# A change to a kernel

A Trainium2 kernel in Tile for eight cores. Each change is traced through the code before it is run; then its result is given, and at the end why.

## The inputs

From the reference program:

~~~python
D_MODEL = 1024
BATCH = 1
SEQ = 256
DEPTH = 2
ATTN_HEAD_DIM = 64
ATTN_GROUPS = ((128, 1), (512, 4), (2048, 16))
ATTN_HEADS_PER_GROUP = 4
ATTN_HEADS = ATTN_HEADS_PER_GROUP * len(ATTN_GROUPS)
ATTN_WIDTH = ATTN_HEADS * ATTN_HEAD_DIM
ATTN_OUT_WIDTH = ATTN_HEADS_PER_GROUP * ATTN_HEAD_DIM
BAND_BLOCK = 128
CONV_WIDTH = 3 * D_MODEL // 4
CONV_K = 3
HGRN_HEAD_DIM = 128
HGRN_WIDTH = 3 * D_MODEL // 4
HGRN_HEADS = HGRN_WIDTH // HGRN_HEAD_DIM
HGRN_CHUNK = 64
LB_FLOOR = 1e-30
N_BRANCHES = 3
SPLIT_SIZES = (ATTN_WIDTH,) * 3 + (CONV_WIDTH,) * 3 + (HGRN_WIDTH,) * 4 + (D_MODEL,) * N_BRANCHES
IN_COLS = sum(SPLIT_SIZES)
D_FF_DENSE = 2816
N_EXPERTS = 8
TOP_K = 2
D_FF_EXPERT = 3584
N_DENSE = (DEPTH + 1) // 2
N_MOE = DEPTH // 2
RMS_EPS = 1e-6
NEG_BIG = -1e30
kernel_name = "hybrid_dilated_attn_shortconv_hgrn2_moe"
_drawn_inputs = setup_float32
def setup_float32(seed: int = 0) -> dict:
    key = jax.random.key(0)
    ks = jax.random.split(key, 22)
    f32 = jnp.float32
    def nrm(k, shape, fan_in):
        return jax.random.normal(k, shape, f32) * (fan_in ** -0.5)
    def gain(k, shape):
        return 1.0 + 0.1 * jax.random.normal(k, shape, f32)
    return {
        "x": jax.random.normal(ks[0], (BATCH, SEQ, D_MODEL), f32),
        "attn_norm": gain(ks[1], (DEPTH, D_MODEL)),
        "ffn_norm": gain(ks[2], (DEPTH, D_MODEL)),
        "w_in": nrm(ks[3], (DEPTH, D_MODEL, IN_COLS), D_MODEL),
        "q_norm": gain(ks[4], (DEPTH, ATTN_HEAD_DIM)),
        "k_norm": gain(ks[5], (DEPTH, ATTN_HEAD_DIM)),
        "conv_w": nrm(ks[6], (DEPTH, CONV_K, CONV_WIDTH), CONV_K),
        "hgrn_lower_bounds": 0.5 * jax.random.normal(ks[7], (DEPTH, HGRN_WIDTH), f32),
        "hgrn_out_norm": gain(ks[8], (DEPTH, HGRN_HEAD_DIM)),
        "w_proj_a": nrm(ks[9], (DEPTH, ATTN_OUT_WIDTH, D_MODEL), ATTN_OUT_WIDTH),
        "w_proj_b": nrm(ks[10], (DEPTH, CONV_WIDTH, D_MODEL), CONV_WIDTH),
        "w_proj_c": nrm(ks[11], (DEPTH, HGRN_WIDTH, D_MODEL), HGRN_WIDTH),
        "w_out": nrm(ks[12], (DEPTH, D_MODEL, D_MODEL), D_MODEL),
        "dense_w1": nrm(ks[13], (N_DENSE, D_MODEL, D_FF_DENSE), D_MODEL),
        "dense_w3": nrm(ks[14], (N_DENSE, D_MODEL, D_FF_DENSE), D_MODEL),
        "dense_w2": nrm(ks[15], (N_DENSE, D_FF_DENSE, D_MODEL), D_FF_DENSE),
        "router_w": nrm(ks[16], (N_MOE, D_MODEL, N_EXPERTS), D_MODEL),
        "moe_w1": nrm(ks[17], (N_MOE, N_EXPERTS, D_MODEL, D_FF_EXPERT), D_MODEL),
        "moe_w3": nrm(ks[18], (N_MOE, N_EXPERTS, D_MODEL, D_FF_EXPERT), D_MODEL),
        "moe_w2": nrm(ks[19], (N_MOE, N_EXPERTS, D_FF_EXPERT, D_MODEL), D_FF_EXPERT),
    }
def setup_float32(seed=0):
    import zlib
    import numpy as np
    out = dict(_drawn_inputs(seed))
    spreads = {}
    factors = {'k_norm': 2.928, 'hgrn_lower_bounds': 3.389}
    for name, (base, spread) in spreads.items():
        noise = np.random.default_rng([zlib.crc32(name.encode()), seed]).standard_normal(out[name].shape)
        drawn = base * np.exp(spread * noise) if base else spread * noise
        out[name] = __import__('jax').numpy.asarray(drawn.astype(out[name].dtype))
    for name, factor in factors.items():
        out[name] = (out[name] * factor).astype(out[name].dtype)
    return out
def setup_inputs():
    return {k: jnp.asarray(v).astype(jnp.bfloat16) for k, v in setup_float32(0).items()}
~~~

## The kernel

This version passes the check below. Parts that the changes do not touch are left out, as marked.

~~~python
import numpy as np
import ml_dtypes
import concourse.bass as bass
from concourse import mybir
BF = mybir.dt.bfloat16
F32 = mybir.dt.float32
I32 = mybir.dt.int32
F16 = mybir.dt.float16
ALU = mybir.AluOpType
ACT = mybir.ActivationFunctionType
AX = mybir.AxisListType
EPS = 1e-6
LEVELS = (64, 32, 16, 8, 4, 2, 1)
CAP = 96
MOE_BUFS = 7
AHEAD = 1200 << 10
LN_SHIFT = float(2.0 ** 40)
BIG = 43.0
LN_OFF = float(40.0 * np.log(2.0))
GROUP = [list(range(8))]
AXES = ("core_a", "core_b", "hbm")
def input_shard_spec():
# ... lines 23 to 34 left out
def _hgrn_constants():
    p = np.arange(128)[:, None]
    c = np.arange(128)[None, :]
    m, mask = [], []
    for h in LEVELS:
        r = c // (2 * h) * 2 * h + h - 1
        m.append(np.where(c <= r, (p > c) & (p <= r), (p > r) & (p <= c)))
        blk = np.repeat(np.arange(128 // (2 * h)), h)
        mask.append((p // (2 * h) == blk) & (p % (2 * h) < h))
    iota = np.tile(np.arange(3 * CAP), (128, 1))
    return (
        np.concatenate(m + [p > c, p <= c, iota], axis=1).astype(np.float16),
        np.concatenate([np.eye(128), p < c] + mask, axis=1).astype(np.float32),
    )
def _attention_bias():
    t = np.arange(256)[:, None]
    s = np.arange(256)[None, :]
    out = []
    for window, d in ((128, 1), (512, 4), (2048, 16)):
        ok = (s <= t) & ((t - s) % d == 0) & ((t - s) // d <= window // d)
        out.append(np.where(ok, 0.0, -1e30))
    b = np.stack(out, axis=1).astype(np.float32)
    return b.reshape(2, 128, 768)
def kernel(tc, ins, outs):
    nc = tc.nc
# ... lines 60 to 66 left out
    with es:
        ent = es.enter_context
        cst = ent(tc.sbuf_pool(name="cst", bufs=1))
        wts = ent(tc.sbuf_pool(name="wts", bufs=1))
        moe = ent(tc.sbuf_pool(name="moe", bufs=MOE_BUFS))
        wk = ent(tc.sbuf_pool(name="wk", bufs=1))
        psh = ent(tc.psum_pool(name="psh", bufs=3))
        psa = ent(tc.psum_pool(name="psa", bufs=3))
        psc = ent(tc.psum_pool(name="psc", bufs=2))
        def bank(chain="h", dt=F32):
            pool = {"h": psh, "a": psa, "c": psc}[chain]
            n = 512 if dt == F32 else 1024
            return pool.tile([128, n], dt, name="b" + chain, tag="b" + chain)
        mm = nc.tensor.matmul
        V, S, P = nc.vector, nc.scalar, nc.gpsimd
        def after(inst, earlier):
            tc.add_manual_dep(inst.ins, earlier.ins.name, mybir.DependencyInfo(mybir.DependencyClass.NoSync, mybir.DependencyReason.DATA), reason="order")
            return inst
        xin = wk.tile([128, 2, 1024], BF, name="xin", tag="t0")
        xv = ins["x"][0].rearrange("(a p) f -> p a f", p=128)
        for a in range(2):
            nc.sync.dma_start(out=xin[:, a, :], in_=xv[:, a, :])
        pid = nc.sync.partition_id()
        head = pid % 6
        slot = pid // 2
        qhalf = pid % 2
        vpid = nc.vector.partition_id()
        small = ent(nc.allow_non_contiguous_dma(reason="small parameter vectors"))
        bulk = []
        def load(out, in_):
            d = nc.sync.dma_start(out=out, in_=in_)
            n = 2 * int(np.prod(out.shape))
            if out.shape[-1] < 256:
                n *= 2
            if bulk:
                after(d, bulk[-1][0])
            behind = n
            for earlier, m in reversed(bulk):
                behind += m
                if behind > AHEAD:
                    tc.add_manual_dep(d.ins, earlier.ins.name, mybir.DependencyInfo(mybir.DependencyClass.Sync, mybir.DependencyReason.DATA), reason="pace")
                    break
            bulk.append((d, n))
            return d
        def halves(out, in_):
            n = out.shape[1] // 2
            load(out[:, 0:n], in_[:, 0:n])
            load(out[:, n:], in_[:, n:])
        W = {}
        def load_proj(l):
            w = ins["w_in"][l].rearrange("(k p) f -> p k f", p=128)
            hg = wts.tile([128, 8, 4, 128], BF, name="w_hg", tag="w_hg")
            for j in range(3):
                halves(hg[:, :, j, :], w[:, :, bass.ds(4608 + j * 768 + head * 128, 128)])
            if l == 0:
                load(hf[:, 0:1152], c_f16[:, 0:1152])
            at = wts.tile([128, 8, 3, 3, 64], BF, name="w_at", tag="w_at")
            for j in (1, 2, 0):
                for g in range(3):
                    load(at[:, :, j, g, :], w[:, :, bass.ds(j * 768 + g * 256 + slot * 64, 64)])
            if l == 0:
                for i in range(2):
                    load(cw_b[:, 3 * i:3 * i + 3], ins["conv_w"][i].rearrange("j c -> c j")[bass.ds(pid * 96, 96), :])
                load(hb[:, 128:704], c_b16[:, 128:704])
                load(abias[:], c_bias[:, :, :].rearrange("h t s -> (h t) s")[bass.ds(qhalf * 128, 128), :])
            cv = wts.tile([128, 8, 3, 96], BF, name="w_cv", tag="w_cv")
            for j in range(3):
                load(cv[:, :, j, :], w[:, :, bass.ds(2304 + j * 768 + pid * 96, 96)])
            halves(hg[:, :, 3, :], w[:, :, bass.ds(6912 + head * 128, 128)])
            W[l] = (hg, at, cv)
        def load_gates(l):
            w = ins["w_in"][l].rearrange("(k p) f -> p k f", p=128)
            gt = wts.tile([128, 8, 3, 128], BF, name="w_gt", tag="w_gt")
            for j in range(3):
                halves(gt[:, :, j, :], w[:, :, bass.ds(7680 + j * 1024 + pid * 128, 128)])
            W[l] += (gt,)
        def load_merge(l):
            wpa = wts.tile([64, 4, 128], BF, name="wpa", tag="wpa")
            load(wpa[:], ins["w_proj_a"][l].rearrange("(h e) f -> e h f", e=64))
            wpb = wts.tile([128, 6, 128], BF, name="wpb", tag="wpb")
            load(wpb[:].rearrange("p k f -> p (k f)"), ins["w_proj_b"][l].rearrange("(p k) f -> p (k f)", k=6))
            wpc = wts.tile([128, 6, 128], BF, name="wpc", tag="wpc")
            load(wpc[:], ins["w_proj_c"][l].rearrange("(k p) f -> p k f", p=128))
            wo = wts.tile([128, 8, 128], BF, name="wo", tag="wo")
            load(wo[:].rearrange("p k f -> p (k f)"), ins["w_out"][l].rearrange("(p k) f -> p (k f)", k=8))
            W[l] += (wpa, wpb, wpc, wo)
        ones = cst.tile([128, 128], BF, name="ones")
        nc.vector.memset(ones[:], 1.0)
        ones4 = cst.tile([128, 512], BF, name="ones4")
        nc.vector.memset(ones4[:], 1.0)
        def warm(n, src=None, chain="c"):
            b = bank(chain)
            src = ones[:] if src is None else src
            for _ in range(n):
                mm(b[:, 0:256], src, ones4[0:src.shape[0], 0:256], start=True, stop=True, skip_group_check=True)
        warm(18)
        hb = cst.tile([128, hb_np.shape[1]], BF, name="hb")
        ident, trib, MASK = hb[:, 0:128], hb[:, 128:256], hb[:, 256:704]
        hf = cst.tile([128, hf_np.shape[1]], F16, name="hf")
        M_KQ, M_GT, M_LE, iota = hf[:, 0:896], hf[:, 896:1024], hf[:, 1024:1152], hf[:, 1152:1152 + 3 * CAP]
        gr = cst.tile([32, 128], BF, name="gr")
        nc.scalar.dma_start(out=gr[0:16, :], in_=ins["attn_norm"].rearrange("l (k p) -> (l k) p", p=128))
        nc.scalar.dma_start(out=gr[16:32, :], in_=ins["ffn_norm"].rearrange("l (k p) -> (l k) p", p=128))
        nc.scalar.dma_start(out=hb[:, 0:128], in_=c_b16[:, 0:128])
        S.preload_act_table_set("natural_log_exp_and_others")
        og_b = cst.tile([128, 2], BF, name="og_b")
        qkg = cst.tile([64, 4], BF, name="qkg")
        for l in range(2):
            nc.gpsimd.dma_start(out=qkg[:, l:l + 1], in_=ins["q_norm"][l].rearrange("(p o) -> p o", o=1))
            nc.gpsimd.dma_start(out=qkg[:, 2 + l:3 + l], in_=ins["k_norm"][l].rearrange("(p o) -> p o", o=1))
            nc.gpsimd.dma_start(out=og_b[:, l:l + 1], in_=ins["hgrn_out_norm"][l].rearrange("(p o) -> p o", o=1))
        abias = cst.tile([128, 768], BF, name="abias")
        cw_b = cst.tile([96, 6], BF, name="cw_b")
        load_proj(0)
        lbb = cst.tile([128, 2, 128], BF, name="lbb")
        for l in range(2):
            load(lbb[:, l, :], ins["hgrn_lower_bounds"][l:l + 1, bass.ds(head * 128, 128)].broadcast_to([128, 128]))
        gf = cst.tile([128, 4, 8], F32, name="gf")
        tb = bank("c", BF)
        nc.tensor.transpose(tb[:, 0:32], gr[:], ident[0:32, 0:32])
        V.tensor_copy(gf[:].rearrange("p l k -> p (l k)"), tb[:, 0:32])
        gown = cst.tile([128, 4], F32, name="gown")
        qks = cst.tile([64, 2], F32, name="qks")
        nc.vector.scalar_tensor_tensor(out=qks[:], in0=qkg[:, 0:2], scalar=0.125, in1=qkg[:, 2:4], op0=ALU.mult, op1=ALU.mult)
        ogn = cst.tile([128, 2], F32, name="ogn")
        V.tensor_scalar(out=ogn[:], in0=og_b[:], scalar1=-1.0, scalar2=None, op0=ALU.mult)
        cw = cst.tile([96, 6], F32, name="cw")
        nc.vector.tensor_copy(cw[:], cw_b[:])
        taps = cst.tile([96, 6, 96], BF, name="taps")
        def diagonals(l):
            for j in range(3 * l, 3 * l + 3):
                P.tensor_scalar(out=taps[:, j, :], in0=ident[0:96, 0:96], scalar1=cw[:, j:j + 1], scalar2=None, op0=ALU.mult)
        diagonals(0)
        eps_t = cst.tile([128, 1], F32, name="eps_t")
        nc.vector.memset(eps_t[:], EPS)
        onesf = cst.tile([128, 128], F32, name="onesf")
        P.memset(onesf[:], 1.0)
        identf = cst.tile([128, 128], F32, name="identf")
        P.tensor_copy(identf[:], ident)
        def softplus(out, in_):
            S.activation(out=out, in_=in_, func=ACT.Exp)
            return S.activation(out=out, in_=out, func=ACT.Ln, bias=1.0)
        def sigmoid_neg(out, in_):
            V.tensor_scalar(out=out, in0=in_, scalar1=BIG, scalar2=None, op0=ALU.min)
            softplus(out, out)
            return S.activation(out=out, in_=out, func=ACT.Exp, scale=-1.0)
        def flat(n, name):
            return moe.tile([128, n], BF, name=name, tag=name[:4])
        def load_dense():
            w1 = flat(4096, "mw13_1")[:, 0:2816].rearrange("p (k f) -> p k f", k=8)
            w3 = flat(4096, "mw13_2")[:, 0:2816].rearrange("p (k f) -> p k f", k=8)
            halves(w1, ins["dense_w1"][0].rearrange("(k p) f -> p k f", p=128))
            halves(w3, ins["dense_w3"][0].rearrange("(k p) f -> p k f", p=128))
            w2 = [flat(2048, "mw2x_1").rearrange("p (k f) -> p k f", k=2), flat(2048, "mw2x_2")]
            halves(w2[0], ins["dense_w2"][0][0:256, :].rearrange("(k p) f -> p k f", p=128))
            load(w2[1][0:96, 0:1024], ins["dense_w2"][0][256:352, :])
            W["dense"] = (w1, w3, [w2[0][:, 0, :], w2[0][:, 1, :], w2[1][:, 0:1024]])
        rwo = cst.tile([128, 8], BF, name="rwo")
        zeros = cst.tile([128, 128], BF, name="zeros")
        P.memset(zeros[:], 0.0)
        G = 14
        def load_moe(g, start=None, tiles=None):
            put = start or (lambda out, in_: halves(out, in_))
            w13, w2 = tiles or (flat(4096, "mw13"), flat(2048, "mw2x"))
            w13 = w13[:, 0:4096].rearrange("p (c k f) -> p c k f", c=2, k=8)
            w2 = w2[:, 0:2048].rearrange("p (k f) -> p k f", k=2)
            cs = bass.ds(256 * g, 256)
            put(out=w13[:, 0], in_=ins["moe_w1"][0, 0].rearrange("(k p) f -> p k f", p=128)[:, :, cs])
            put(out=w13[:, 1], in_=ins["moe_w3"][0, 0].rearrange("(k p) f -> p k f", p=128)[:, :, cs])
            put(out=w2, in_=ins["moe_w2"][0, 0][cs, :].rearrange("(k p) f -> p k f", p=128))
            return w13[:, 0], w13[:, 1], w2
        @contextlib.contextmanager
        def exchanges(dsts):
            with tc.collective(replica_groups=GROUP, shared_outs=[d[:] for d in dsts], sems=len(dsts)) as cc:
                sems, incs = list(cc.sems), {}
                def start(i, src, **how):
                    incs[i] = cc.remote_dma_broadcast_einops(dsts[i][:], src, remote_sem=sems[i], **(how or {"repeat": "R p f -> S p R f"}))
                def land(i):
                    cc.wait_inc(sems[i], incs[i], acquire=[dsts[i][:]])
                def send(i, src, **how):
                    start(i, src, **how)
                    land(i)
                yield start, land, send, cc.rebase
        load_merge(0)
        load_gates(0)
        load(hf[:, 1152:], c_f16[:, 1152:])
        load_dense()
        ss = wk.tile([128, 2], F32, name="ss", tag="ss")
        for a in range(2):
            junk = wk.tile([128, 1024], BF, name="junk", tag="ec")
            S.activation(out=junk[:], in_=xin[:, a, :], func=ACT.Square, accum_out=ss[:, a:a + 1])
        xg = wk.tile([128, 8, 256], BF, name="xg", tag="xg", bufs=2)
        tbs = [bank("h", BF), bank("a", BF)]
        for a in range(2):
# ... lines 261 to 263 left out
        for k in range(8):
            src = tbs[k // 4][:, (k % 4) * 256:(k % 4) * 256 + 256]
            if k % 2:
                S.activation(out=xg[:, k, 0:256], in_=src, func=ACT.Copy, scale=gf[:, 0, k:k + 1])
            else:
                V.tensor_scalar(out=xg[:, k, 0:256], in0=src, scalar1=gf[:, 0, k:k + 1], scalar2=None, op0=ALU.mult)
        xsb = wk.tile([128, 2, 128], BF, name="xsb", tag="xb")
        V.tensor_copy(xsb[:], xin[:, :, bass.ds(vpid * 128, 128)])
        V.tensor_copy(gown[:], gf[:, :, bass.ds(vpid, 1)].rearrange("p l o -> p (l o)"))
        xs = wk.tile([128, 256], F32, name="xs", tag="xs", bufs=2)
        def own_slice():
            b = bank("c", BF)
            for a in range(2):
                nc.tensor.transpose(b[:, a * 128:a * 128 + 128], xsb[:, a, :], ident)
            V.tensor_copy(xs[:], b[:, 0:256])
            return xs, times_gain(xs, 2)
        def rms(ss):
            r = wk.tile([128, 2], F32, name="rcol", tag="rcol")
            S.activation(out=r[:], in_=ss[:], func=ACT.Ln, scale=1.0 / 1024, bias=eps_t[:])
            S.activation(out=r[:], in_=r[:], func=ACT.Exp, scale=-0.5)
            return r
        def gathered(st):
            ss = wk.tile([128, 2], F32, name="ss", tag="ss")
            V.tensor_reduce(out=ss[:], in_=st[:].rearrange("p r (h a) -> p a r h", a=2), axis=AX.XY, op=ALU.add)
            return rms(ss)
        def spread(rcol, on=None):
            dr = wk.tile([128, 2, 128], F32, name="dr", tag="dr")
            rb = bank("c")
            for a in range(2):
                (on or P).tensor_scalar(out=dr[:, a, :], in0=ident, scalar1=rcol[:, a:a + 1], scalar2=None, op0=ALU.mult)
                mm(rb[:, a * 128:a * 128 + 128], onesf[:], dr[:, a, :], start=True, stop=True, skip_group_check=True)
            rrow = wk.tile([128, 256], F32, name="rrow", tag="rrow")
            S.activation(out=rrow[:], in_=rb[:, 0:256], func=ACT.Copy)
            return rrow[:]
        def mixer(l, xg, xs, rcol, gi):
            hg, at, cv, wpa, wpb, wpc, wo, gt = W[l]
            sig = wk.tile([128, 2, 256], F32, name="sig", tag="sig")
            sf = wk.tile([128, 2, 256], F32, name="sf", tag="sf")
            qs = wk.tile([128, 2, 128], BF, name="qs", tag="qs")
            vv = wk.tile([128, 2, 128], BF, name="vv", tag="vv")
            pbs = []
            for a in range(2):
                pb = bank("h")
                for k in range(8):
                    mm(pb[:, 0:384], xg[:, k, a * 128:a * 128 + 128], hg[:, k, 0:3, :], start=k == 0, stop=k == 7)
                pbs.append(pb)
            if l == 0:
                warm(16)
            rneg = wk.tile([128, 2], F32, name="rneg", tag="rneg")
            V.tensor_scalar(out=rneg[:], in0=rcol[:], scalar1=-1.0, scalar2=None, op0=ALU.mult)
            rkv = wk.tile([128, 3, 1], F32, name="rkv", tag="rkv")
            V.tensor_copy(rkv[:, 0:2, 0], rcol[:])
            V.tensor_copy(rkv[:, 2, :], rcol[:, bass.ds(vqh, 1)])
            apb = []
            for a in range(3):
                pb = bank("a")
                for k in range(8):
                    if a < 2:
                        mm(pb[:, 0:384], xg[:, k, a * 128:a * 128 + 128], at[:, k, 1:3, :, :], start=k == 0, stop=k == 7)
                    else:
                        mm(pb[:, 0:192], xg[:, k, bass.ds(tqh * 128, 128)], at[:, k, 0, :, :], start=k == 0, stop=k == 7)
                apb.append(pb)
# ... lines 326 to 333 left out
            lh = wk.tile([128, 2, 128], F16, name="lh", tag="lh")
# ... lines 335 to 341 left out
            kb = wk.tile([128, 2, 128], BF, name="kb", tag="kb")
            V.tensor_scalar(out=kb[:], in0=f, scalar1=-1.0, scalar2=1.0, op0=ALU.mult, op1=ALU.add)
            rrow = spread(rcol)
            r2 = wk.tile([96, 256], F32, name="r2", tag="dr")
            P.tensor_tensor(out=r2[:], in0=rrow[0:96], in1=rrow[0:96], op=ALU.mult)
            r2row = r2[:]
            def gate(n, lo, lhs):
                pb = bank("c")
                for j in range(n):
# ... lines 351 to 367 left out
            gm = wk.tile([128, 256], F32, name="gm", tag="gm")
            sg = wk.tile([128, 4, 256], F32, name="sg", tag="sg")
            def hgrn_gate():
                gate(1, 0, lambda j: hg[:, :, 3, :])
                P.tensor_tensor(out=gm[:], in0=gm[:], in1=sg[:, 0, :], op=ALU.mult)
            if l:
                hgrn_gate()
            va = wk.tile([128, 2, 3, 64], BF, name="va", tag="va")
            sqa = wk.tile([128, 3, 3, 64], F32, name="sqa", tag="sqa")
            rq = wk.tile([128, 3, 3], F32, name="rq", tag="rq")
# ... lines 378 to 387 left out
            nrm = wk.tile([128, 9, 64], BF, name="nrm", tag="nrm")
            for a, pb in enumerate(apb):
                V.tensor_tensor(out=nrm[:, a * 3:a * 3 + 3, :], in0=pb[:, 0:192].rearrange("p (g e) -> p g e", g=3), in1=rq[:, a, :].unsqueeze(2).broadcast_to([128, 3, 64]), op=ALU.mult)
            kT = wk.tile([64, 3, 2, 128], BF, name="kT", tag="kT")
            qT = wk.tile([64, 3, 128], BF, name="qT", tag="qT")
# ... lines 393 to 403 left out
            mx = wk.tile([128, 2], F32, name="mx", tag="mx")
# ... lines 405 to 413 left out
            nmax = wk.tile([128, 1], F32, name="nmax", tag="nmax")
            V.tensor_scalar(out=nmax[:], in0=mx[:, 0:1], scalar1=mx[:, 1:2], scalar2=-1.0, op0=ALU.max, op1=ALU.mult)
            pr = wk.tile([128, 768], BF, name="pr", tag="pr")
            dd = wk.tile([128, 2], F32, name="dd", tag="dd")
# ... lines 418 to 420 left out
            den = wk.tile([128, 1], F32, name="den", tag="den")
            V.tensor_tensor(out=den[:], in0=dd[:, 0:1], in1=dd[:, 1:2], op=ALU.add)
            V.reciprocal(out=den[:], in_=den[:])
            dg = wk.tile([128, 128], BF, name="dg", tag="dg")
            V.tensor_scalar(out=dg[:], in0=ident, scalar1=den[:], scalar2=None, op0=ALU.mult)
            pT = wk.tile([128, 768], BF, name="pT", tag="pT")
            for lo, hi in ((0, 4), (4, 6)):
# ... lines 428 to 430 left out
                if lo == 0:
                    S.activation(out=pT[:, 0:512], in_=pt[:], func=ACT.Copy)
                else:
                    S.activation(out=pT[:, 512:768], in_=pt[:, 0:256], func=ACT.Copy)
            ob = bank("a")
            for j in range(6):
                mm(ob[0:64, 0:128], va[:, j % 2, j // 2, :], pT[:, j * 128:j * 128 + 128], start=j == 0, stop=j == 5)
            ma = wk.tile([64, 128], BF, name="ma", tag="ma")
# ... lines 439 to 441 left out
            QE = wk.tile([128, 2, 7, 128], BF, name="QE", tag="QE")
            KE = wk.tile([128, 2, 7, 128], BF, name="KE", tag="KE")
            kqT = wk.tile([128, 2, 2, 128], BF, name="kqT", tag="kqT")
            lT = wk.tile([128, 2, 128], BF, name="lT", tag="lT")
            for a in range(2):
                E = wk.tile([128, 8, 128], BF, name="E", tag="E", bufs=2)
                for part in range(2):
                    d = bank("h")
                    n = 512 if part == 0 else 384
                    mm(d[:, 0:n], lh[:, a, :], M_KQ[:, part * 512:part * 512 + n], start=True, stop=True, skip_group_check=True)
                    if part:
                        mm(d[:, 384:512], lh[:, a, :], M_LE if a else M_GT, start=True, stop=True, skip_group_check=True)
                    S.activation(out=E[:, part * 4:part * 4 + 4, :].rearrange("p j t -> p (j t)"), in_=d[:], func=ACT.Exp, scale=-1.0)
                g3 = bank("h")
                mm(g3[:, 0:128], kb[:, a, :], ident, start=True, stop=True, skip_group_check=True)
                mm(g3[:, 128:256], qs[:, a, :], ident, start=True, stop=True, skip_group_check=True)
                S.activation(out=kqT[:, a, :, :].rearrange("p c t -> p (c t)"), in_=g3[:, 0:256], func=ACT.Copy)
                V.tensor_tensor(out=KE[:, a, :, :], in0=E[:, 0:7, :], in1=kqT[:, a, 0:1, :].broadcast_to([128, 7, 128]), op=ALU.mult)
                V.tensor_tensor(out=QE[:, a, :, :], in0=E[:, 0:7, :], in1=kqT[:, a, 1:2, :].broadcast_to([128, 7, 128]), op=ALU.mult)
                P.tensor_tensor(out=lT[:, a, :], in0=kqT[:, a, a, :], in1=E[:, 7, :], op=ALU.mult)
            sc = wk.tile([128, 2, 576], BF, name="sc", tag="sc")
            scL = wk.tile([128, 128], BF, name="scL", tag="scL")
            for a in range(2):
# ... lines 465 to 471 left out
                if a == 1:
                    mm(s2[:, 128:256], lT[:, 0, :], lT[:, 1, :], start=True, stop=True, skip_group_check=True)
                    S.activation(out=scL[:], in_=s2[:, 128:256], func=ACT.Copy)
            oT = bank()
            for a in range(2):
# ... lines 477 to 483 left out
            sqo = wk.tile([128, 256], BF, name="sqo", tag="sqo")
            S.activation(out=sqo[:], in_=oT[:, 0:256], func=ACT.Square)
            so = bank("h")
            mm(so[:, 0:256], ones[:], sqo[:], start=True, stop=True)
            rn = wk.tile([128, 256], F32, name="rn", tag="rn")
            S.activation(out=rn[:], in_=so[:, 0:256], func=ACT.Ln, scale=1.0 / 128, bias=eps_t[:])
            S.activation(out=rn[:], in_=rn[:], func=ACT.Exp, scale=-0.5)
            V.scalar_tensor_tensor(out=rn[:], in0=oT[:, 0:256], scalar=ogn[:, l:l + 1], in1=rn[:], op0=ALU.mult, op1=ALU.mult)
            mc = wk.tile([128, 256], BF, name="mc", tag="mc")
            V.tensor_tensor(out=mc[:], in0=gm[:], in1=rn[:], op=ALU.mult)
            c1, c2 = bank("c"), bank("c")
            for j, o in ((0, c1[0:96, 0:256]), (2, c1[0:96, 256:512]), (1, c2[0:96, 0:256])):
                for k in range(8):
                    mm(o, cv[:, k, j, :], xg[:, k, 0:256], start=k == 0, stop=k == 7, skip_group_check=True)
            xb = wk.tile([96, 2, 256], F32, name="xbb", tag="xc")
            S.activation(out=xb[:, 0, :], in_=c1[0:96, 0:256], func=ACT.Copy)
            S.activation(out=xb[:, 1, :], in_=c2[0:96, 0:256], func=ACT.Copy)
            P.tensor_tensor(out=xb[:, 0, :], in0=xb[:, 0, :], in1=r2row, op=ALU.mult)
            P.tensor_tensor(out=xb[:, 1, :], in0=xb[:, 1, :], in1=rrow[0:96], op=ALU.mult)
            u = wk.tile([96, 258], BF, name="uc", tag="u")
            P.memset(u[:, 0:2], 0.0)
            V.tensor_tensor(out=u[:, 2:258], in0=c1[0:96, 256:512], in1=xb[:, 0, :], op=ALU.mult)
            for j in range(3):
                mm(c2[0:96, 256:512], taps[:, 3 * l + j, :], u[:, 2 - j:258 - j], start=j == 0, stop=j == 2, skip_group_check=True)
            mb = wk.tile([96, 256], BF, name="mb", tag="mb")
            V.tensor_tensor(out=mb[:], in0=c2[0:96, 256:512], in1=xb[:, 1, :], op=ALU.mult)
            if l:
                load_more(0)
            eb = wk.tile([128, 6, 256], BF, name="eb", tag="eb")
            ec = wk.tile([128, 8, 256], BF, name="ec", tag="ec")
            ea = wk.tile([64, 8, 128], BF, name="ea", tag="ea")
            em = wk.tile([128, 8, 256], BF, name="em", tag="t0")
            xn = slices_of_x(36 if l else 4)
            with exchanges([eb, ea, ec, em, *xn]) as (start, land, send, _):
                start(0, mb[:], repeat="R (p j) t -> S (R p) j t", sizes={"j": 6})
                start(1, ma[:])
                start(2, mc[:])
                for n in range(3):
                    land(n)
                return merge(l, xg, xs, gi, rrow, gate, sg, eb, ea, ec, em, xn, start, land, send)
        def merge(l, xg, xs, gi, rrow, gate, sg, eb, ea, ec, em, xn, start, land, send):
            hg, at, cv, wpa, wpb, wpc, wo, gt = W[l]
            gate(2, 1, lambda j: gt[:, :, j, :])
            gate(1, 3, lambda j: gt[:, :, 2, :])
            if l:
                load_more(1)
            warm(12)
            if l == 0:
                xs = own_slice()
            mg = wk.tile([128, 3, 256], F32, name="mg", tag="xc")
            def branch(i, pairs):
                y = bank("ahc"[i])
                for n, (w, e) in enumerate(pairs):
                    mm(y[:, 0:256], w, e, start=n == 0, stop=n == len(pairs) - 1)
                V.tensor_tensor(out=mg[:, i, :], in0=y[:, 0:256], in1=sg[:, 1 + i, :], op=ALU.mult)
            branch(1, [(wpb[:, r, :], eb[:, r, :]) for r in range(6)])
            branch(0, [(wpa[:, h, :], ea[:, 2 * h:2 * h + 2, :].rearrange("p r t -> p (r t)")) for h in range(4)])
            warm(6)
            V.tensor_tensor(out=mg[:, 0, :], in0=mg[:, 0, :], in1=mg[:, 1, :], op=ALU.add)
            branch(2, [(wpc[:, r, :], ec[:, r, :]) for r in range(6)])
            mgb = wk.tile([128, 256], BF, name="mgb", tag="mgb")
            V.tensor_tensor(out=mgb[:], in0=mg[:, 0, :], in1=mg[:, 2, :], op=ALU.add)
            send(3, mgb[:], repeat="R (p j) t -> S (R p) j t", sizes={"j": 8})
            warm(16, mgb[:, 0:128])
            xd = bank("c")
            for r in range(8):
                mm(xd[:, 0:256], wo[:, r, :], em[:, r, :], start=r == 0, stop=r == 7)
            return residual(xs, xd[:, 0:256], gi, xn, lambda i, xb: start(4 + i, xb), lambda i: land(4 + i), l == 1)
        marks = []
        def slices_of_x(n):
            return wk.tile([128, 8, 256], BF, name="xg", tag="xg", bufs=2), wk.tile([128, 8, n], BF, name="st", tag="st")
        def residual(xs, delta, gi, dst, start, land, route=False):
            xg, st = dst
            xb = wk.tile([128, 256], BF, name="xb", tag="xb")
            gained = V.scalar_tensor_tensor(out=xb[:], in0=delta, scalar=gown[:, gi:gi + 1], in1=xs[1][:], op0=ALU.mult, op1=ALU.add)
            xn = wk.tile([128, 256], F32, name="xs", tag="xs", bufs=2)
            marks.append(after(V.tensor_tensor(out=xn[:], in0=delta, in1=xs[0][:], op=ALU.add), gained))
            warm(5)
            if route:
                xt = wk.tile([128, 256], BF, name="xt", tag="mgb")
                tb = bank("a", BF)
                for a in range(2):
                    nc.tensor.transpose(tb[:, a * 128:a * 128 + 128], xb[:, a * 128:a * 128 + 128], ident)
                V.tensor_copy(xt[:], tb[:, 0:256])
            else:
                start(0, xb[:])
            sq = wk.tile([128, 256], BF, name="sq", tag="sqo")
            S.activation(out=sq[:], in_=xn[:], func=ACT.Square)
            n = 18 if route else 2
            sb = bank("a")
            for a in range(2):
                cols = slice(a * 128, a * 128 + 128)
                if route:
                    mm(sb[:, 2 + 8 * a:10 + 8 * a], xb[:, cols], rwo[:], start=True, stop=True, skip_group_check=True)
                mm(sb[:, a:a + 1], sq[:, cols], ones[:, 0:1], start=True, stop=True, skip_group_check=True)
            so = wk.tile([128, 2 * n], BF, name="so", tag="so")
            V.tensor_copy(so[:, 0:n], sb[:, 0:n])
            V.tensor_tensor(out=so[:, n:], in0=sb[:, 0:n], in1=so[:, 0:n], op=ALU.subtract)
            start(1, so[:])
            if route:
                start(0, xt[:])
                land(1)
                return xg, xn, st, lambda: land(0)
            land(0)
            land(1)
            warm(16, xb[:, 128:256])
            return xg, (xn, times_gain(xn, gi + 2 if gi < 2 else gi - 1)), gathered(st)
        def times_gain(xn, gi):
            x = wk.tile([128, 256], F32, name="xsg", tag="xsg")
            P.tensor_scalar(out=x[:], in0=xn[:], scalar1=gown[:, gi:gi + 1], scalar2=None, op0=ALU.mult)
            return x
        def dense(xg, xs, rcol, gi):
            ey = wk.tile([128, 8, 256], BF, name="ey", tag="ec")
            xn = slices_of_x(4)
            with exchanges([ey, *xn]) as (start, land, send, _):
                return dense_body(xg, xs, rcol, gi, ey, xn, start, land, send)
        def dense_body(xg, xs, rcol, gi, ey, xn, start, land, send):
            w1, w3, w2 = W["dense"]
            rrow = spread(rcol, V)
            act = wk.tile([128, 3, 256], BF, name="act", tag="pr")
            for j in range(3):
                n = 128 if j < 2 else 96
                pb = bank("c" if j == 1 else "h")
                for c, w in ((0, w1), (1, w3)):
                    for k in range(8):
                        mm(pb[0:n, c * 256:c * 256 + 256], w[:, k, j * 128:j * 128 + n], xg[:, k, 0:256], start=k == 0, stop=k == 7, skip_group_check=True)
                h = wk.tile([128, 2, 256], F32, name="h13", tag="E", bufs=2)
# ... lines 611 to 613 left out
            my = wk.tile([128, 8, 256], BF, name="my", tag="sg")
            after(S.preload_act_table_set("natural_log_exp_and_others"), silu)
            for c in range(4):
                pb = bank("hahc"[c])
                for d in range(2):
                    for j in range(3):
                        n = 128 if j < 2 else 96
                        dd = c * 2 + d
                        mm(pb[:, d * 256:d * 256 + 256], w2[j][0:n, dd * 128:dd * 128 + 128], act[0:n, j, :], start=j == 0, stop=j == 2, skip_group_check=True)
                dst = my[:, c * 2:c * 2 + 2, :].rearrange("p d t -> p (d t)")
                if c % 2 == 0:
                    V.tensor_copy(dst, pb[:])
                else:
                    S.activation(out=dst, in_=pb[:], func=ACT.Copy)
            send(0, my[:], rearrange="R p S f -> S p R f")
            warm(14, my[:, 7, 0:128])
            xd = bank("c")
            for r in range(8):
                mm(xd[:, 0:256], ident, ey[:, r, :], start=r == 0, stop=r == 7)
            return residual(xs, xd[:, 0:256], gi, xn, lambda i, xb: start(1 + i, xb), lambda i: land(1 + i))
        vqh = vpid % 2
        tqh = nc.tensor.partition_id() % 2
        state = mixer(0, xg, None, rms(ss), 2)
        state = dense(*state, 1)
        load_proj(1)
        load(rwo[:], ins["router_w"][0][bass.ds(pid * 128, 128), :])
        mw = [load_moe(g) for g in range(3)]
        load_merge(1)
        load_gates(1)
        mw += [load_moe(g) for g in range(3, MOE_BUFS)]
        def load_more(part):
            def over(tag, n):
                return wts.tile([128, n], BF, name=tag + "_m", tag=tag)
            if part == 0:
                mw.append(load_moe(MOE_BUFS, tiles=(over("w_hg", 4096), over("w_cv", 2304))))
                return
            mw.append(load_moe(MOE_BUFS + 1, tiles=(over("w_at", 4608), over("w_gt", 3072))))
            mw.extend(load_moe(g) for g in range(MOE_BUFS + 2, G))
        lbv = cst.tile([128, 128], F32, name="lbv")
        oml = cst.tile([128, 128], F32, name="oml")
        after(V.tensor_tensor(out=lbv[:], in0=lbb[:, 0, :], in1=lbb[:, 1, :], op=ALU.subtract), marks[-1])
        diagonals(1)
        sigmoid_neg(lbv[:], lbv[:])
        V.tensor_scalar(out=oml[:], in0=lbv[:], scalar1=-1.0, scalar2=1.0, op0=ALU.mult, op1=ALU.add)
        V.tensor_scalar(out=lbv[:], in0=lbv[:], scalar1=1e-30, scalar2=None, op0=ALU.max)
        xg, xs, st, land_x = mixer(1, *state, 3)
        def cleared(chain, stop=False):
            y = [bank(chain), bank(chain)]
            for b in y:
                mm(b[:, :], zeros[:], ones4[:], start=True, stop=stop, skip_group_check=True)
            return y
        yt = cleared("c")
        warm(12, chain="a")
        ls = wk.tile([128, 18], F32, name="ls")
        V.tensor_reduce(out=ls[:], in_=st[:].rearrange("p r (h c) -> p c r h", h=2), axis=AX.XY, op=ALU.add)
        lo = ls[:, 2:18].rearrange("p (a e) -> p a e", a=2)
        rcol = rms(ls[:, 0:2])
        top = wk.tile([128, 2, 8], F32, name="top")
        for a in range(2):
            V.max(out=top[:, a, :], in_=lo[:, a, :])
        selb = wk.tile([128, 2, 8], BF, name="selb")
        V.tensor_tensor(out=selb[:], in0=lo, in1=top[:, :, 1:2].broadcast_to([128, 2, 8]), op=ALU.is_ge)
        pb = bank("h")
# ... lines 677 to 681 left out
        own = wk.tile([128, 2, 2, 1], F32, name="own")
        V.tensor_tensor(out=own[:, 1], in0=selb[:, :, bass.ds(vpid, 1)], in1=rcol[:].unsqueeze(2), op=ALU.mult)
        pos = wk.tile([128, 3, 8], F32, name="pos")
        V.tensor_copy(pos[:].rearrange("p a e -> p (a e)"), pb[:, 0:24])
        V.tensor_copy(own[:, 0], pos[:, 0:2, bass.ds(vpid, 1)])
        def dispatch(places):
            pm = wk.tile([128, 2, CAP], BF, name="pm", tag="pm")
            for a in range(2):
                V.tensor_scalar(out=pm[:, a, :], in0=places, scalar1=own[:, 0, a, :], scalar2=own[:, 1, a, :], op0=ALU.is_equal, op1=ALU.mult)
            hgT = wk.tile([128, 8, CAP], BF, name="hgT", tag="pT")
            for c in range(2):
                b = bank("h")
                for d in range(4):
                    for a in range(2):
                        dd = c * 4 + d
                        mm(b[:, d * CAP:d * CAP + CAP], xg[:, dd, a * 128:a * 128 + 128], pm[:, a, :], start=a == 0, stop=a == 1, skip_group_check=True)
                dst = hgT[:, c * 4:c * 4 + 4, :].rearrange("p d t -> p (d t)")
                if c:
                    S.activation(out=dst, in_=b[:, 0:4 * CAP], func=ACT.Copy)
                else:
                    done = V.tensor_copy(dst, b[:, 0:4 * CAP])
            return hgT, done
        def hidden(hgT, w1, w3):
            hb = bank("h")
            for c, w in ((0, w1), (1, w3)):
                for j in range(2):
                    o = hb[:, (2 * c + j) * CAP:(2 * c + j) * CAP + CAP]
                    for k in range(8):
                        mm(o, w[:, k, j * 128:j * 128 + 128], hgT[:, k, :], start=k == 0, stop=k == 7, skip_group_check=True)
            si = wk.tile([128, 2 * CAP], F32, name="si", tag="si", bufs=2)
            S.activation(out=si[:], in_=hb[:, 0:2 * CAP], func=ACT.Silu)
            act = wk.tile([128, 2, CAP], BF, name="ea_act", tag="ea_act", bufs=3)
            V.tensor_tensor(out=act[:].rearrange("p j t -> p (j t)"), in0=hb[:, 2 * CAP:4 * CAP], in1=si[:], op=ALU.mult)
            return act
        def second(yo, act, w2, last=False):
            for j in range(2):
                for c in range(2):
                    mm(yo[c][0:CAP, :], act[:, j, :], w2[:, j, c * 512:c * 512 + 512], start=False, stop=last and j == 1, skip_group_check=True)
        def second_t(yt, act, w2, last=False):
            for j in range(2):
                for d in range(8):
                    mm(yt[d // 4][:, d % 4 * CAP:d % 4 * CAP + CAP], w2[:, j, d * 128:d * 128 + 128], act[:, j, :], start=False, stop=last and j == 1 and d % 4 == 3, skip_group_check=True)
        def slots_out(yo):
            yb = wk.tile([CAP, 1024], BF, name="yb", tag="u")
            V.tensor_copy(yb[:, 0:512], yo[0][0:CAP, :])
            S.activation(out=yb[:, 512:1024], in_=yo[1][0:CAP, :], func=ACT.Copy)
            return yb
        def first_pass(between):
            acts = []
            for g in range(G):
# ... lines 732 to 734 left out
                if g == G - 1:
                    ytb = wk.tile([128, 8, CAP], BF, name="ytb", tag="kT")
# ... lines 737 to 747 left out
        ex = wk.tile([128, 2, 9], F32, name="ex")
        V.tensor_tensor(out=ex[:, :, 0:8], in0=lo, in1=top[:, :, 0:1].broadcast_to([128, 2, 8]), op=ALU.subtract)
        V.tensor_tensor(out=ex[:, :, 8:9], in0=top[:, :, 1:2], in1=top[:, :, 0:1], op=ALU.subtract)
        V.tensor_tensor(out=ex[:], in0=ex[:], in1=rcol[:].unsqueeze(2).broadcast_to([128, 2, 9]), op=ALU.mult)
        last_exp = S.activation(out=ex[:], in_=ex[:], func=ACT.Exp)
        after(S.preload_act_table_set("silu_and_others"), last_exp)
        dn = wk.tile([128, 2, 1], F32, name="dn")
        V.tensor_scalar(out=dn[:], in0=ex[:, :, 8:9], scalar1=1.0, scalar2=None, op0=ALU.add)
        V.reciprocal(out=dn[:], in_=dn[:])
        comb = wk.tile([128, 2, 8], F32, name="comb")
        V.tensor_tensor(out=comb[:], in0=ex[:, :, 0:8], in1=selb[:], op=ALU.mult)
        V.tensor_tensor(out=comb[:], in0=comb[:], in1=dn[:].broadcast_to([128, 2, 8]), op=ALU.mult)
        cmax = wk.tile([1, 1], F32, name="cmax")
        V.tensor_reduce(out=cmax[:], in_=pos[0:1, 2, :], axis=AX.X, op=ALU.max)
        cnt = wk.tile([1, 1], I32, name="cnt")
        V.tensor_copy(cnt[:], cmax[:])
        pgT = wk.tile([CAP, 8, 256], BF, name="pgT", tag="sg")
        def gated(e2):
            tb = bank("a", BF)
            for e in (e2, e2 + 1):
                pg = wk.tile([128, 2, CAP], BF, name="pg", tag="pg", bufs=2)
                for a in range(2):
                    place = V.tensor_scalar(out=pg[:, a, :], in0=iota[:, 0:CAP], scalar1=pos[:, a, e:e + 1], scalar2=comb[:, a, e:e + 1], op0=ALU.is_equal, op1=ALU.mult)
                    if e == 0:
                        after(place, hgT_done)
                    o = (e - e2) * 256 + a * 128
                    nc.tensor.transpose(tb[0:CAP, o:o + 128], pg[:, a, :], ident)
            V.tensor_copy(pgT[:, e2:e2 + 2, :].rearrange("p e t -> p (e t)"), tb[0:CAP, 0:512])
        xt = wk.tile([128, 256], F32, name="xt", tag="rrow")
        def own_tokens():
            b = bank("a")
            for a in range(2):
                mm(b[:, a * 128:a * 128 + 128], xs[:, a * 128:a * 128 + 128], identf[:], start=True, stop=True, skip_group_check=True)
            V.tensor_copy(xt[:], b[:, 0:256])
        def between(g):
            if 2 <= g < 6:
                gated(2 * g - 4)
            if g == 7:
                own_tokens()
        yb = first_pass(between)
        n = nc.values_load(cnt[0:1, 0:1], min_val=0, max_val=256)
        ry = wk.tile([CAP, 8, 128], BF, name="ry", tag="eb")
        rx = wk.tile([128, 8, 2, 128], BF, name="rx", tag="xg", bufs=2)
        eo = wk.tile([128, 8, 256], BF, name="eo", tag="ec")
# ... lines 792 to 794 left out
        with tc.If(n > CAP):
            ym = wk.tile([128, 2, 1024], BF, name="ym", tag="xc")
            V.memset(ym[:], 0.0)
            gx = wk.tile([128, 2, 1], F32, name="gx")
            V.tensor_copy(gx[:], comb[:, :, bass.ds(vpid, 1)])
            with tc.For_i(1, 3, 1) as i:
# ... lines 801 to 807 left out
                px = wk.tile([128, 2, CAP], BF, name="px", tag="pg", bufs=2)
# ... lines 809 to 812 left out
                pxT = wk.tile([CAP, 256], BF, name="pxT", tag="pm")
# ... lines 814 to 828 left out
        fo = wk.tile([128, 256], BF, name="fo")
# ... lines 830 to 832 left out
        V.tensor_tensor(out=fo[:], in0=fb[:, 0:256], in1=xt[:], op=ALU.add)
        send(2, fo[:])
        oo = wk.tile([128, 2, 8, 128], BF, name="oo", tag="t0")
# ... lines 836 to 842 left out
~~~

## The check

Each version is built for the chip and then run in the instruction-level simulator with its race detector on. The run must end, and the outputs must be finite and agree with the reference within bounds. A version can fail by a data race, a semaphore race, a deadlock, NaN or inf, wrong values, a read of memory that it has not written, or a refusal by the build. The simulator fills memory that was never written with NaN and refuses most reads of bytes that still belong to an earlier tile. Tile gives a tile its slot at its first write; tiles of one tag take their slots in the order in which the code first writes them, while other ready work may be reordered; a deadlock over slots is found when the kernel is built.

## Change 1, to the kernel above

~~~diff
--- before.py
+++ after.py
@@ -93,21 +93,30 @@
         vpid = nc.vector.partition_id()
         small = ent(nc.allow_non_contiguous_dma(reason="small parameter vectors"))
         bulk = []
+        waiting = []
         def load(out, in_):
-            d = nc.sync.dma_start(out=out, in_=in_)
-            n = 2 * int(np.prod(out.shape))
-            if out.shape[-1] < 256:
-                n *= 2
-            if bulk:
-                after(d, bulk[-1][0])
-            behind = n
-            for earlier, m in reversed(bulk):
-                behind += m
-                if behind > AHEAD:
-                    tc.add_manual_dep(d.ins, earlier.ins.name, mybir.DependencyInfo(mybir.DependencyClass.Sync, mybir.DependencyReason.DATA), reason="pace")
-                    break
-            bulk.append((d, n))
-            return d
+            waiting.append((out, in_))
+        def flow(n=None, gate=None):
+            n = len(waiting) if n is None else n if n >= 0 else len(waiting) + n
+            for out, in_ in [waiting.pop(0) for _ in range(n)]:
+                d = nc.sync.dma_start(out=out, in_=in_)
+                n = 2 * int(np.prod(out.shape))
+                if out.shape[-1] < 256:
+                    n *= 2
+                if bulk:
+                    after(d, bulk[-1][0])
+                if gate is not None:
+                    behind_of(d, gate)
+                    gate = None
+                behind = n
+                for earlier, m in reversed(bulk):
+                    behind += m
+                    if behind > AHEAD:
+                        behind_of(d, earlier)
+                        break
+                bulk.append((d, n))
+        def behind_of(d, earlier):
+            tc.add_manual_dep(d.ins, earlier.ins.name, mybir.DependencyInfo(mybir.DependencyClass.Sync, mybir.DependencyReason.DATA), reason="pace")
         def halves(out, in_):
             n = out.shape[1] // 2
             load(out[:, 0:n], in_[:, 0:n])
@@ -251,6 +260,7 @@
         load_gates(0)
         load(hf[:, 1152:], c_f16[:, 1152:])
         load_dense()
+        flow(-3)
         ss = wk.tile([128, 2], F32, name="ss", tag="ss")
         for a in range(2):
             junk = wk.tile([128, 1024], BF, name="junk", tag="ec")
@@ -490,7 +500,7 @@
             S.activation(out=rn[:], in_=rn[:], func=ACT.Exp, scale=-0.5)
             V.scalar_tensor_tensor(out=rn[:], in0=oT[:, 0:256], scalar=ogn[:, l:l + 1], in1=rn[:], op0=ALU.mult, op1=ALU.mult)
             mc = wk.tile([128, 256], BF, name="mc", tag="mc")
-            V.tensor_tensor(out=mc[:], in0=gm[:], in1=rn[:], op=ALU.mult)
+            mc_done = V.tensor_tensor(out=mc[:], in0=gm[:], in1=rn[:], op=ALU.mult)
             c1, c2 = bank("c"), bank("c")
             for j, o in ((0, c1[0:96, 0:256]), (2, c1[0:96, 256:512]), (1, c2[0:96, 0:256])):
                 for k in range(8):
@@ -509,6 +519,10 @@
             V.tensor_tensor(out=mb[:], in0=c2[0:96, 256:512], in1=xb[:, 1, :], op=ALU.mult)
             if l:
                 load_more(0)
+            if l == 0:
+                load_proj(1)
+                load(rwo[:], ins["router_w"][0][bass.ds(pid * 128, 128), :])
+                mw.extend(load_moe(g) for g in range(3))
             eb = wk.tile([128, 6, 256], BF, name="eb", tag="eb")
             ec = wk.tile([128, 8, 256], BF, name="ec", tag="ec")
             ea = wk.tile([64, 8, 128], BF, name="ea", tag="ea")
@@ -518,6 +532,7 @@
                 start(0, mb[:], repeat="R (p j) t -> S (R p) j t", sizes={"j": 6})
                 start(1, ma[:])
                 start(2, mc[:])
+                flow((5, 4)[l], mc_done)
                 for n in range(3):
                     land(n)
                 return merge(l, xg, xs, gi, rrow, gate, sg, eb, ea, ec, em, xn, start, land, send)
@@ -542,14 +557,19 @@
             V.tensor_tensor(out=mg[:, 0, :], in0=mg[:, 0, :], in1=mg[:, 1, :], op=ALU.add)
             branch(2, [(wpc[:, r, :], ec[:, r, :]) for r in range(6)])
             mgb = wk.tile([128, 256], BF, name="mgb", tag="mgb")
-            V.tensor_tensor(out=mgb[:], in0=mg[:, 0, :], in1=mg[:, 2, :], op=ALU.add)
+            mgb_done = V.tensor_tensor(out=mgb[:], in0=mg[:, 0, :], in1=mg[:, 2, :], op=ALU.add)
+            flow((3, 3)[l], mgb_done)
             send(3, mgb[:], repeat="R (p j) t -> S (R p) j t", sizes={"j": 8})
             warm(16, mgb[:, 0:128])
             xd = bank("c")
             for r in range(8):
                 mm(xd[:, 0:256], wo[:, r, :], em[:, r, :], start=r == 0, stop=r == 7)
+            if l == 0:
+                load_merge(1)
+                load_gates(1)
+                mw.extend(load_moe(g) for g in range(3, 5))
             return residual(xs, xd[:, 0:256], gi, xn, lambda i, xb: start(4 + i, xb), lambda i: land(4 + i), l == 1)
-        marks = []
+        marks, mw = [], []
         def slices_of_x(n):
             return wk.tile([128, 8, 256], BF, name="xg", tag="xg", bufs=2), wk.tile([128, 8, n], BF, name="st", tag="st")
         def residual(xs, delta, gi, dst, start, land, route=False):
@@ -578,7 +598,8 @@
                 mm(sb[:, a:a + 1], sq[:, cols], ones[:, 0:1], start=True, stop=True, skip_group_check=True)
             so = wk.tile([128, 2 * n], BF, name="so", tag="so")
             V.tensor_copy(so[:, 0:n], sb[:, 0:n])
-            V.tensor_tensor(out=so[:, n:], in0=sb[:, 0:n], in1=so[:, 0:n], op=ALU.subtract)
+            so_done = V.tensor_tensor(out=so[:, n:], in0=sb[:, 0:n], in1=so[:, 0:n], op=ALU.subtract)
+            flow({2: 15, 1: 27, 3: None}[gi], so_done)
             start(1, so[:])
             if route:
                 start(0, xt[:])
@@ -624,7 +645,8 @@
                 if c % 2 == 0:
                     V.tensor_copy(dst, pb[:])
                 else:
-                    S.activation(out=dst, in_=pb[:], func=ACT.Copy)
+                    my_done = S.activation(out=dst, in_=pb[:], func=ACT.Copy)
+            flow(4, my_done)
             send(0, my[:], rearrange="R p S f -> S p R f")
             warm(14, my[:, 7, 0:128])
             xd = bank("c")
@@ -635,12 +657,7 @@
         tqh = nc.tensor.partition_id() % 2
         state = mixer(0, xg, None, rms(ss), 2)
         state = dense(*state, 1)
-        load_proj(1)
-        load(rwo[:], ins["router_w"][0][bass.ds(pid * 128, 128), :])
-        mw = [load_moe(g) for g in range(3)]
-        load_merge(1)
-        load_gates(1)
-        mw += [load_moe(g) for g in range(3, MOE_BUFS)]
+        mw += [load_moe(g) for g in range(5, MOE_BUFS)]
         def load_more(part):
             def over(tag, n):
                 return wts.tile([128, n], BF, name=tag + "_m", tag=tag)
~~~

### Trace

1. The diff, hunk by hunk.
 - `load` now only appends `(out, in_)` to `waiting`. New `flow(n, gate)` pops entries and issues `nc.sync.dma_start`. `behind_of` wraps the Sync dependency.
 - `flow(-3)` is added after `load_dense()`.
 - `mc_done` names the `mc` product.
 - In `mixer`, for l == 0, `load_proj(1)`, the `rwo` load and three `load_moe` calls are queued (tags w_hg, w_at, w_cv, mw13, mw2x).
 - `flow((5, 4)[l], mc_done)` follows three `start` calls.
 - In `merge`: `mgb_done`, `flow((3, 3)[l], mgb_done)`, then `load_merge(1)`, `load_gates(1)` and two `load_moe` calls for l == 0.
 - `mw` is created beside `marks`.
 - `residual`: `so_done` and `flow({2: 15, 1: 27, 3: None}[gi], so_done)`.
 - `dense_body`: `my_done` and `flow(4, my_done)`.
 - The old block of loads after `dense` shrinks to groups 5 and 6.

2. Does `flow` compute its count properly? The expression gives the full length for None, n for n >= 0, and len + n for negative n. The list of popped entries is built before the body reassigns `n` to bytes, so the reassignment does no harm. `gate` is cleared after the first transfer, and later transfers chain with `after(d, bulk[-1][0])`. The old callers ignore the return value of `load`, so its new None return is harmless. Closed.

3. What is queued when `flow(-3)` runs?
 - `load_proj(0)`: three `halves` of hg give 6, hf 1, at 9, `cw_b` 2, hb 1, abias 1, cv 3, the last hg `halves` 2. Total 25.
 - lbb adds 2, making 27. `load_merge(0)` adds 4, making 31. `load_gates(0)` adds 6, making 37. The tail of hf makes 38.
 - `load_dense` adds 2 + 2 + 2 + 1 = 7, making 45.
 `flow(-3)` issues 42 and leaves the three dense w2 pieces. All layer-0 mixer weights are therefore issued before `mixer(0, ...)` is traced.

4. Which reads stand in the code between the queueing of an entry and `flow(-3)`? The region runs from `load_proj(0)` to `load_dense()`.
 - `nc.tensor.transpose(tb[:, 0:32], gr[:], ident[0:32, 0:32])` reads gr and hb[:, 0:128]. Both are written by direct `nc.scalar.dma_start`, not by `load`. Closed.
 - The `qks` product reads qkg, written by `nc.gpsimd.dma_start`. Closed. `ogn` reads og_b, likewise written directly.
 - `P.tensor_copy(identf[:], ident)` reads hb[:, 0:128]. Closed.
 - `nc.vector.tensor_copy(cw[:], cw_b[:])` reads cw_b over [96, 6]. Its only printed writers are `load(cw_b[:, 3 * i:3 * i + 3], ...)` in `load_proj`, under `if l == 0`. These were the two DMAs issued inside `load_proj(0)` before the change. Now they are entries 17 and 18 of `waiting` and become DMAs only at `flow(-3)`, well below the copy.

5. Can anything put the cw_b write before that copy? Tile builds its dependencies from the order in which instructions are traced. At the copy, no access to cw_b exists, so there is no read-after-write edge. When `flow(-3)` later emits the two DMAs, they are seen as writes following a read, so an edge can only hold them behind the copy. No earlier `flow` call exists: the diff adds one after `load_dense()` and the others inside `mixer`, `merge`, `residual` and `dense_body`, which are all called later. The tile is from pool `cst` with its own tag and no earlier tile or memset in the printed lines writes it. A tile gets its slot at its first write, so the copy reads a tile that has not even received one.
 Finding: `cw_b` is read before it is written. All 96 by 6 elements are affected, for both layers.

6. Where would the bytes go? `diagonals(0)` multiplies ident by `cw[:, j:j + 1]` into taps, and the convolution matmul `mm(c2[0:96, 256:512], taps[:, 3 * l + j, :], ...)` uses them. NaN would spread from there, but the read at the copy is met first.

7. Do later counts starve a reader? In mixer 0 the queue holds 3, then `load_proj(1)` adds 20 (6 + 9 + 3 + 2), rwo 1, and three groups at 6 each add 18: 42. `flow(5)` issues the three w2 pieces of dense and two hg halves, leaving 37. `flow(3)` leaves 34. The merge, gates and two groups add 4 + 6 + 12, giving 56. `flow(15)` leaves 41. In dense `flow(4)` leaves 37, then `flow(27)` leaves 10. Issued since the dense pieces: 51, and proj 20 + rwo 1 + groups 18 + merge 4 + gates 6 is 49. So every layer-1 mixer weight and rwo is issued before `mixer(1, ...)`. Only ten pieces of groups 3 and 4 remain. Closed by that count.

8. Are the experts complete? Groups 5 and 6 add 12, making 22; `load_more(0)` adds 6, making 28; `flow(4)` leaves 24. `load_more(1)` adds 6 + 30, making 60; `flow(3)` leaves 57; `flow(None)` at gi == 3 issues them all before `first_pass`. Any slot wait there is for the release of an earlier tile of the same tag; the body of `first_pass` is partly left out, so nothing is rested on it.

9. Do the refills of weight slots overtake readers? hg of layer 1 is written after `flow(5)` in mixer 0, when the layer-0 hg products feeding `mc` are already traced. The gt refill comes in `residual` or later, after the `gate` calls of `merge`. wpa, wpb, wpc and wo are refilled after the xd matmuls. `W[1]` is a separate tuple, so the running layer keeps its own tiles. No fault seen.

10. Are the new gate operands available? `my_done` is bound on c = 1 and c = 3 before `flow(4, my_done)`. `mw` exists before `mixer(0, ...)` is called, and the later `mw += ...` extends the same list. Closed.

11. Weighing. The queue arithmetic is sound from `flow(-3)` on. The fault is the copy of `cw_b` standing above the only `flow` that could fill it, certain on every schedule, and met during the kernel's opening. NaN in the outputs would be a consequence. The forecast is a failure by a read of memory not yet written.

Verdict before the run: it reads memory that it has not written, or goes out of bounds (chance of passing: 3 in 100).

### Result

The version read memory that it had not written, or went out of bounds.

~~~text
concourse.bass_interp.WorkerFailure: Worker process crashed during simulation: 1 (exit code 1), 2 (exit code 1), 3 (exit code 1), 4 (exit code 1), 5 (exit code 1), 6 (exit code 1), 7 (exit code 1), 8 (exit code 1)
Worker 1 raised RuntimeError: Attempt to read data for sbuf tensor cw_b_161 (id: 15) accessed memory that's uninitialized
(The other workers' errors are in this exception's `raised`, and on stderr.)
~~~

## Trying a fix

Step 5 found it. The uninitialized `cw_b_161` is the tile that `nc.vector.tensor_copy(cw[:], cw_b[:])` reads. Its two DMAs must be traced above that copy; a `flow()` directly after `load_proj(0)` supplies them, in unchanged queue order, and keeps every later deferral.

~~~diff
--- before.py
+++ after.py
@@ -188,4 +188,5 @@
         cw_b = cst.tile([96, 6], BF, name="cw_b")
         load_proj(0)
+        flow()
         lbb = cst.tile([128, 2, 128], BF, name="lbb")
         for l in range(2):
~~~

The new call issues 25 entries, both `cw_b` pieces included, so the copy waits for them. The later `flow(-3)` finds 20, issues 17 and leaves the same three dense pieces, so all later counts stand. No other printed read there depends on a queued load. The remaining risk is a second fault hidden behind this early stop, such as a read in a left-out line; it is modest. Chance of passing: 84 in 100.

The patched version passed the check.

The run confirms that the copy now finds `cw_b` written and that no second fault stood behind it in this check; the patched version was not run on a chip. The patch cures the fault and adds no order that the kernel before the change lacked: those 25 loads were already issued at that point. It gives up none of the later deferrals. Tracing the `cw` copy and `diagonals(0)` below `flow(-3)` is another possible mend, not tested.

## Why change 1 failed

The deciding rule is that Tile derives a read's wait only from writes already traced, and a queued entry is not a write until `flow` pops it. In the kernel before the change, `load` called `nc.sync.dma_start` at once, which protected these lines. A chip would be harmed too, by the code's order: nothing loads `cw_b` before the copy, so `taps` for both layers would be built from whatever bytes were there (not run).

The trace in hindsight. The forecast was right, and by the real cause; steps 4 and 5 decided it. The counts of 45 queued, 42 issued and three kept recount correctly. Step 7's counts recount as well: its 42 already holds the three kept pieces (3 + 20 + 1 + 18), and two pieces of the 12 for groups 3 and 4 go out early, so its "Only ten pieces" stands. Step 8's counts recount too. The failing run stopped before the later queue counts mattered; the patched version ran through them and passed.

To carry over. When a change turns an immediate load into a queued one, find for each queued entry the flush that pops it, which need not be the first one, and check that no read of the bytes it is to supply stands above that flush, since Tile orders a read only after writes already traced.
